# A change to a kernel

A Trainium2 kernel in raw Bass for eight cores. Each change is traced through the code before it is run; then its result is given, and at the end why.

## The inputs

From the reference program:

~~~python
D_MODEL = 2048
BATCH = 8
SEQ = 2048
DEPTH = 1
CHUNK = 128
A_WIDTH = D_MODEL
A_GROUPS = 8
A_GROUP_DIM = A_WIDTH // A_GROUPS
B_HEADS = 8
B_HEAD_DIM = D_MODEL // B_HEADS // 2
B_QK = B_HEADS * 2 * B_HEAD_DIM
B_V = B_HEADS * 2 * B_HEAD_DIM
Q_BLOCK = 128
EPS = 1e-6
SUBLN_EPS = 1e-5
SPLIT_SIZES = (A_WIDTH, A_WIDTH, A_WIDTH, B_QK, B_QK, B_V, B_V, D_MODEL, D_MODEL)
IN_COLS = sum(SPLIT_SIZES)
SPLIT_POINTS = tuple(int(v) for v in np.cumsum(SPLIT_SIZES)[:-1])
def setup_inputs(seed: int = 0) -> dict:
    key = jax.random.key(seed)
    ks = jax.random.split(key, 20)
    f32 = jnp.float32
    L = DEPTH
    nrm = lambda k, shape, s: jax.random.normal(k, shape, f32) * s
    return {
        "x": jax.random.normal(ks[0], (BATCH, SEQ, D_MODEL), f32),
        "c": jax.random.normal(ks[1], (BATCH, D_MODEL), f32),
        "w_ada": nrm(ks[2], (L, D_MODEL, 3 * D_MODEL), 0.5 * D_MODEL ** -0.5),
        "b_ada": nrm(ks[3], (L, 3 * D_MODEL), 0.01),
        "norm_gain": 1.0 + nrm(ks[4], (L, D_MODEL), 0.02),
        "w_in": nrm(ks[5], (L, D_MODEL, IN_COLS), D_MODEL ** -0.5),
        "ln_v_gain": 1.0 + nrm(ks[6], (L, A_WIDTH), 0.02),
        "ln_v_bias": nrm(ks[7], (L, A_WIDTH), 0.01),
        "w_spatial": nrm(ks[8], (L, A_GROUPS, CHUNK, CHUNK), CHUNK ** -0.5),
        "b_spatial": 1.0 + nrm(ks[9], (L, A_GROUPS, CHUNK), 0.02),
        "lambda_q1": nrm(ks[10], (L, B_HEAD_DIM), 0.1),
        "lambda_k1": nrm(ks[11], (L, B_HEAD_DIM), 0.1),
        "lambda_q2": nrm(ks[12], (L, B_HEAD_DIM), 0.1),
        "lambda_k2": nrm(ks[13], (L, B_HEAD_DIM), 0.1),
        "subln_gain": 1.0 + nrm(ks[14], (L, 2 * B_HEAD_DIM), 0.02),
        "w_branch_a": nrm(ks[15], (L, A_WIDTH, D_MODEL), A_WIDTH ** -0.5),
        "w_branch_b": nrm(ks[16], (L, B_V, D_MODEL), B_V ** -0.5),
        "w_out": nrm(ks[17], (L, D_MODEL, D_MODEL), D_MODEL ** -0.5),
        "final_norm_gain": 1.0 + nrm(ks[18], (D_MODEL,), 0.02),
    }
~~~

## The kernel

This version passes the check below. Parts that the changes do not touch are left out, as marked.

~~~python
import math
from contextlib import ExitStack
import numpy as np
import concourse.bass as bass
import concourse.mybir as mybir
from concourse.bass_utils import run_bass_kernel_spmd
F32 = mybir.dt.float32
BF16 = mybir.dt.bfloat16
AF = mybir.ActivationFunctionType
ALU = mybir.AluOpType
AX = mybir.AxisListType
LAM_INIT = 0.8 - 0.6 * math.exp(-0.3 * 0)
EPS = 1e-6
SUBLN_EPS = 1e-5
def build_program(S, D):
    NT = S // 128
    NB = S // 512
    DC = D // 128
    ND = D // 512
    H = D // 256
    G = D // 256
    NR = H * NT
    assert S == 2048 and D == 2048
    nc = bass.Bass("TRN2", target_bir_lowering=False)
    def din(name, shape):
        return nc.dram_tensor(name, list(shape), F32, kind="ExternalInput").ap()
# ... lines 27 to 46 left out
    y = nc.dram_tensor("y", [S, D], F32, kind="ExternalOutput").ap()
    yaT = nc.dram_tensor("yaT", [D, S], BF16, kind="Internal").ap()
    ybT = nc.dram_tensor("ybT", [D, S], BF16, kind="Internal").ap()
    sgT = [nc.dram_tensor("sgT%d" % i, [D, S], BF16, kind="Internal").ap() for i in range(2)]
    mT = nc.dram_tensor("mT", [D, S], BF16, kind="Internal").ap()
# ... lines 52 to 54 left out
    BASE = 16512
    RH = BASE
    RG = RH + 65536
    X = RG + 32768
    C = X + 101728
    def at(name, shape, dt, off):
        return nc.alloc_sbuf_tensor_at(name, list(shape), dt, offset=off)
# ... lines 62 to 64 left out
    dist = at("dist", [128, S], F32, C)
    ident_b = at("ident_b", [128, 128], BF16, C + 8192)
# ... lines 67 to 88 left out
    V = [at("V%d" % i, [128, NT, 256], BF16, X + 8192 * i) for i in range(2)]
    gz = at("gz", [128, NT, 256], BF16, X + 16384)
    Sb = [[at("Sb%d%d" % (i, c), [128, S], F32, X + 24576 + 8192 * (2 * i + c)) for c in range(2)] for i in range(2)]
    Eb = [[t[:].bitcast(BF16) for t in p] for p in Sb]
    wT = [at("wT%d" % i, [128, S], BF16, X + 57344 + 4096 * i) for i in range(2)]
    qT = at("qT", [128, 2, S], BF16, X + 65536)
    kT = [at("kT%d" % i, [128, 2, S], BF16, X + 73728 + 8192 * i) for i in range(2)]
    ybst = [at("ybst%d" % i, [128, 2, 512], BF16, X + 90112 + 2048 * i) for i in range(2)]
    tz = [at("tz%d" % i, [128, 256], F32, X + 94208 + 1024 * i) for i in range(2)]
    zt = [at("zt%d" % i, [128, 256], F32, X + 96256 + 1024 * i) for i in range(2)]
    yn = [at("yn%d" % i, [128, 256], BF16, X + 98304 + 512 * i) for i in range(2)]
# ... lines 100 to 109 left out
    gst = [at("gst%d" % i, [128, S], BF16, X + 73728 + 4096 * i) for i in range(2)]
    gstp = [gst[i // 4][:, (i % 4) * 512:(i % 4 + 1) * 512] for i in range(8)]
    XY = at("XY", [128, NT, D], BF16, X)
# ... lines 113 to 149 left out
    NXO = len(xo)
    KQ = [("K", c, tb) for tb in range(NB) for c in range(2)] + [("Q", c, tb) for tb in range(NB) for c in range(2)]
    groups = []
    for tb in range(NB):
        groups += [("K", 0, 0, tb), ("K", 0, 1, tb), ("Q", 0, 0, tb), ("Q", 0, 1, tb)]
    for s in range(NR):
        h, t = divmod(s, NT)
        for q in range(2):
            if t < 8:
                groups.append(("VZ", h, 0, 2 * t + q))
            elif h + 1 < H:
                kind, c, tb = KQ[2 * (t - 8) + q]
                groups.append((kind, h + 1, c, tb))
            else:
                groups.append(("G", 0) + divmod(2 * (t - 8) + q, NB))
    groups += [("G", 1, jj, tb) for jj in range(4) for tb in range(NB)]
    gnum = {gr: n for n, gr in enumerate(groups)}
    nkq, nvz, ngf = [0], [0], [0]
    for gr in groups:
        nkq.append(nkq[-1] + (gr[0] in ("K", "Q")))
        nvz.append(nvz[-1] + (gr[0] == "VZ"))
        ngf.append(ngf[-1] + (gr[0] == "G"))
    def step_groups(s):
        return list(range(16 + 2 * s, 18 + 2 * s)) if s < NR else []
    piece = {}
    for R in range(NR):
        for c in range(2):
            for b in range((R % NT) // 4 + 1):
                piece[(R, c, b)] = len(piece)
    NP_ = len(piece)
    fill = {}
    for s in range(NR + 4):
        if 0 <= s - 3 < NR:
            fill[("y", s - 3)] = len(fill)
        if 0 <= s - 1 < NR:
            for b in range((s - 1) % NT // 8 + 1):
                fill[("w", s - 1, b)] = len(fill)
    def last_fill(R):
        return fill[("w", R, R % NT // 8)]
    jobs = []
    for h in range(H):
        jobs += [("KQ", h), ("VZ", h)]
    jobs += [("G", 0), ("G", 1)]
    jobs += [("V", i) for i in range(ND)]
    jobs += [("A", i) for i in range(D // 256)]
    jobs += [("G", 2), ("ada", 0), ("G", 3), ("ada", 1), ("G", 4), ("ada", 2), ("G", 5), ("ada", 3), ("G", 6), ("G", 7)]
    jobs += [("M", i) for i in range(D // 256)]
    jobs += [("WO", 0), ("WO", 1)]
    jnum = {j: n for n, j in enumerate(jobs)}
    gjobs = jobs[jnum[("G", 2)]:jnum[("M", 0)]]
    landed = []
    total = [0, 0]
    for n, (kind, i) in enumerate(jobs):
        total[n % 2] += 32 if kind in ("KQ", "VZ", "A", "M") else 16
        landed.append(total[n % 2])
    assert jnum[("WO", 0)] % 2 == 0
    with ExitStack() as g:
        def sem(name):
            return g.enter_context(nc.semaphore(name))
        psall = g.enter_context(nc.psum_tensor("psall", [128, 8, 512], F32))
        ps = [psall[:, i, :] for i in range(8)]
        psb = psall[:].bitcast(BF16)
        s_ring = [sem("ring%d_landed" % i) for i in range(2)]
        s_c1 = sem("first_consts_landed")
# ... lines 214 to 233 left out
        s_kq = sem("kq_copied")
        s_vza = sem("v_copied_z_tanh")
        s_zop = sem("z_silu")
        s_gz = sem("z_gain")
        s_gfa = sem("gate_fill_tanh")
        s_gfd = sem("gate_fill_done")
        s_S = sem("score_sums")
        s_ttr = sem("score_biased")
        s_min = sem("score_row_max")
        s_exp = sem("score_exp")
        s_r = sem("map_ratio")
        s_w = sem("maps_combined")
        s_tb = sem("blocks_transposed")
        s_tev = sem("blocks_copied")
        s_pv = sem("pv_sums")
        s_o2 = sem("o_squares")
        s_pl = sem("o_meansq_pool")
        s_rsl = sem("o_rstd")
        s_y = sem("yb_normed")
        s_ybst = [sem("yb%d_stored" % i) for i in range(2)]
        s_wsp = sem("spatial_landed")
        s_wtri = sem("spatial_masked")
        s_wtr = sem("spatial_transposed")
        s_wcp = sem("spatial_f32")
        s_wcb = sem("spatial_bf16")
        s_wsum = sem("spatial_sums")
# ... lines 260 to 271 left out
        s_gev = sem("g_sigmoid")
        s_gst = [sem("sg%d_stored" % i) for i in range(2)]
        s_gsp = [sem("sgp%d_stored" % i) for i in range(8)]
        s_scB = sem("silu_c_wide")
# ... lines 276 to 313 left out
        def wsrc(w, c0, n):
            return w[:, c0:c0 + n].rearrange("(k p) n -> p k n", p=128)
        def load_slab(pool, n):
# ... lines 317 to 328 left out
            else:
# ... lines 330 to 333 left out
                elif kind == "A":
                    lo, hi = wsrc(w_in, i * 256, 256), wsrc(w_in, 2 * D + i * 256, 256)
                else:
                    lo, hi = wsrc(w_a, i * 256, 256), wsrc(w_b, i * 256, 256)
                pool.dma_start(out=slab[s][:, :, 0:256], in_=lo).then_inc(s_ring[s], 16)
                pool.dma_start(out=slab[s][:, :, 256:512], in_=hi).then_inc(s_ring[s], 16)
        def xbuf(tt):
            return tt % 4 if tt < 8 else 4 + tt % 2
        def xuse(tt):
            return tt // 4 + 1 if tt < 8 else (tt - 8) // 2 + 1
        slopes = [2.0 ** (-8.0 * (i + 1) / H) for i in range(H)]
        qscale = 1.0 / math.sqrt(128.0)
        with nc.Block() as block:
            @block.sync
            def _(sp):
# ... lines 349 to 351 left out
                def load_x(tt):
                    sp.dma_start(out=xt[xbuf(tt)][:], in_=x[tt * 128:(tt + 1) * 128, :]).then_inc(s_xt[xbuf(tt)], 16)
                for k in range(DC):
# ... lines 355 to 358 left out
                    if k == 1:
                        sp.dma_start(out=lvec[:], in_=lamv.partition_broadcast(128)).then_inc(s_c2, 16)
                        sp.dma_start(out=G2h[:], in_=sublng.partition_broadcast(128)).then_inc(s_c2, 16)
                        sp.dma_start(out=dist[:], in_=c_dist).then_inc(s_c2, 16)
                        sp.dma_start(out=lng_s[:], in_=lngT).then_inc(s_c2, 16)
                        sp.dma_start(out=lnb_s[:], in_=lnbT).then_inc(s_c2, 16)
                    if k % 2 == 1:
                        tt = k // 2
                        if tt >= 4:
                            sp.wait_ge(s_xs, tt - 3)
                        load_x(tt)
                sp.wait_ge(s_wcd, DC)
                sp.wait_ge(s_wca, DC)
                for tt in range(8, NT):
                    if tt >= 10:
                        sp.wait_ge(s_xs, tt - 1)
                    load_x(tt)
                for gq in range(NB * H):
                    h, tb = divmod(gq, NB)
                    sp.wait_ge(s_tev, fill[("y", 4 * gq + 3)] + 1)
                    sp.dma_start(out=ybT[h * 256:(h + 1) * 256, tb * 512:(tb + 1) * 512].rearrange("(e p) t -> p e t", p=128),
                                 in_=ybst[gq % 2][:]).then_inc(s_ybst[gq % 2], 16)
                    if gq in (NB * H - 3, NB * H - 2):
                        for n_ in (0, 1) if gq == NB * H - 3 else (2, 3):
                            sp.wait_ge(s_gfd, 4 * (n_ + 1))
                            sp.dma_start(out=sgT[0][n_ * 128:(n_ + 1) * 128, :], in_=gst[n_ % 2][:]).then_inc(s_gst[n_ % 2], 16)
                sp.wait_ge(s_S, NP_)
                sp.dma_start(out=wtmp[:], in_=w_sp.rearrange("g t s -> t g s")).then_inc(s_wsp, 16)
                sp.dma_start(out=tril[:], in_=c_tril).then_inc(s_wsp, 16)
                sp.dma_start(out=ident_f[:], in_=c_ident).then_inc(s_wsp, 16)
                sp.dma_start(out=BSt[:], in_=b_sp.partition_broadcast(128)).then_inc(s_wsp, 16)
                for n_ in range(4, 8):
                    sp.wait_ge(s_gfd, 4 * (n_ + 1))
                    sp.dma_start(out=sgT[0][n_ * 128:(n_ + 1) * 128, :], in_=gst[n_ % 2][:]).then_inc(s_gst[n_ % 2], 16)
                for c in range(DC):
                    sp.wait_ge(s_uzd, 12 * (c + 1))
                    sp.dma_start(out=yaT[c * 128:(c + 1) * 128, :], in_=yst[c % 2][:]).then_inc(s_yast[c % 2], 16)
                sp.dma_start(out=gate_bc[:], in_=b_adaG.partition_broadcast(128)).then_inc(s_gb0, 16)
# ... lines 397 to 400 left out
                for n_ in range(8, 28):
                    sp.wait_ge(s_gev, 4 * (n_ - 7))
                    f_, r_ = divmod(n_, DC)
                    sp.dma_start(out=sgT[f_][r_ * 128:(r_ + 1) * 128, :], in_=gst[n_ % 2][:]).then_inc(s_gst[n_ % 2], 16)
                for i in range(2):
                    sp.wait_ge(s_ybst[i], 16 * (NB * H // 2))
                for tb in range(NB):
                    for jj in range(4):
                        q = 4 * tb + jj
                        r_ = 12 + jj
                        sp.wait_ge(s_gev, 80 + q + 1)
                        sp.dma_start(out=sgT[1][r_ * 128:(r_ + 1) * 128, tb * 512:(tb + 1) * 512],
                                     in_=gstp[q % 8]).then_inc(s_gsp[q % 8], 16)
                    sp.dma_start(out=yb_s[tb][:], in_=ybTv[:, :, tb * 512:(tb + 1) * 512]).then_inc(s_yl[tb], 16)
                for i in range(2):
                    sp.wait_ge(s_gst[i], 16 * 14)
                stores = []
                for hh in range(2 * DC):
                    n_, hf = divmod(hh, 2)
                    if hh == 24:
                        for i in range(8):
# ... lines 422 to 424 left out
                    for f2 in range(2):
                        sp.dma_start(out=sg_s[f2][hh % 2][:], in_=sgT[f2][n_ * 128:(n_ + 1) * 128, hf * 1024:(hf + 1) * 1024]
                                     ).then_inc(s_sg[hh % 2], 16)
                    if hf == 1 and n_ >= 1:
                        for tb in range(1, NB):
                            q = 3 * (n_ - 1) + tb - 1
# ... lines 431 to 438 left out
                def load_xo(tt):
                    sp.dma_start(out=xo[tt % NXO][:], in_=x[tt * 128:(tt + 1) * 128, :]).then_inc(s_xo[tt % NXO], 16)
                def store_y(tt):
                    sp.wait_ge(s_on, tt + 1)
                    sp.dma_start(out=y[tt * 128:(tt + 1) * 128, :], in_=xo[tt % NXO][:]).then_inc(s_yo[tt % NXO], 16)
# ... lines 444 to 461 left out
            def _(pool):
                load_slab(pool, 0)
                pool.dma_start(out=ident_b[:], in_=c_ident).then_inc(s_idb, 16)
                pool.wait_ge(s_mh, 1)
                for tt in range(NT):
# ... lines 467 to 471 left out
                def gain(n):
                    m = nvz[n]
                    kind, h, _z, tt = groups[n]
                    pool.wait_ge(s_zop, m + 1)
                    if h:
                        pool.wait_ge(s_y, NT * (h - 1) + tt + 1)
                    pool.tensor_tensor(out=gz[:, tt, :], in0=zt[m % 2][:], in1=G2h[:], op=ALU.mult).then_inc(s_gz, 1)
                pool.wait_ge(s_lam, 5)
                for s in range(NR + 2):
# ... lines 481 to 488 left out
                    R = s - 2
# ... lines 490 to 510 left out
                for i in range(2):
                    pool.wait_ge(s_gst[i], 16 * 14)
                for n_ in range(DC):
                    if n_ % 2 == 0:
# ... lines 515 to 532 left out
                def residual(u, tt, cb):
                    pool.wait_ge(s_xo[tt % NXO], 16 * (tt // NXO + 1))
                    pool.wait_ge(s_tm, u + 1)
                    pool.tensor_tensor(out=xo[tt % NXO][:, cb * 512:(cb + 1) * 512], in0=xo[tt % NXO][:, cb * 512:(cb + 1) * 512],
                                       in1=tm[u % 2][:], op=ALU.add).then_inc(s_res, 1)
                def out_rstd(tt):
                    pool.wait_ge(s_ovar, tt + 1)
                    pool.tensor_tensor(out=r2[:, tt:tt + 1], in0=v2[:, tt:tt + 1], in1=mhalf[:, 0:1], op=ALU.pow).then_inc(s_ors, 1)
# ... lines 541 to 549 left out
            def _(pe):
# ... lines 551 to 571 left out
                def project(n):
                    gr = groups[n]
                    kind = gr[0]
                    if n >= 2:
                        was = groups[n - 2][0]
                        if was == "VZ":
                            pe.wait_ge(s_zop, nvz[n - 2] + 1)
                        elif was == "G":
                            pe.wait_ge(s_gfa, ngf[n - 2] + 1)
                        else:
                            pe.wait_ge(s_kq, nkq[n - 2] + 1)
                    j = jnum[("KQ", gr[1])] if kind in ("K", "Q") else jnum[(kind, gr[1])]
                    pe.wait_ge(s_ring[j % 2], landed[j])
                    sl = slab[j % 2]
                    p_ = ps[n % 2]
                    for k in range(DC):
                        if kind == "VZ":
                            tb, r = divmod(gr[3], 4)
                            ins = pe.matmul(p_, lhsT=hT[:, tb, k, r * 128:(r + 1) * 128], rhs=sl[:, k, :],
                                            start=(k == 0), stop=(k == DC - 1))
                        else:
                            off = {"Q": 0, "K": 256, "G": 0}[kind] + gr[2] * 128
                            ins = pe.matmul(p_, lhsT=sl[:, k, off:off + 128], rhs=hT[:, gr[3], k, :],
                                            start=(k == 0), stop=(k == DC - 1))
                        if k == DC - 1:
                            ins.then_inc(s_pg, 1)
                        yield
# ... lines 599 to 601 left out
                for tb in range(NB):
# ... lines 603 to 605 left out
                    for q in range(4):
                        for i, _m in enumerate(project(4 * tb + q)):
                            if i % 4 == 3 and tb + 1 < NB:
                                quad(nq)
                                nq += 1
                def scores(R, c, b):
                    h, tt = divmod(R, NT)
                    p = piece[(R, c, b)]
                    n = min(512, (tt + 1) * 128 - 512 * b)
                    if b == 0 and c == 0:
                        need = max(gnum[("Q", h, 1, tt // 4)], gnum[("K", h, 1, tt // 4)])
                        pe.wait_ge(s_kq, nkq[need] + 1)
                    if p >= 3:
                        pe.wait_ge(s_ttr, p - 2)
                    pe.matmul(ps[2 + p % 3][:, 0:n], lhsT=qT[:, c, tt * 128:(tt + 1) * 128],
                              rhs=kT[h % 2][:, c, 512 * b:512 * b + n], start=True, stop=True).then_inc(s_S, 1)
                def turn_w(R):
                    tt = R % NT
                    pe.wait_ge(s_w, R + 1)
                    for b in range(tt // 8 + 1):
                        u = fill[("w", R, b)]
                        if u >= 2:
                            pe.wait_ge(s_tev, u - 1)
                        for j in range(8 * b, min(8 * b + 8, tt + 1)):
                            ins = pe.transpose(psb[:, 5 + u % 2, (j % 8) * 128:(j % 8 + 1) * 128],
                                               Eb[R % 2][0][:, j * 128:(j + 1) * 128], ident_b[:])
                        ins.then_inc(s_tb, 1)
                def weigh(R):
                    h, tt = divmod(R, NT)
                    pe.wait_ge(s_tev, last_fill(R) + 1)
                    pe.wait_ge(s_vza, NT * h + tt + 1)
                    if R >= 1:
                        pe.wait_ge(s_y, R)
                    for j in range(tt + 1):
                        ins = pe.matmul(ps[7][:, 0:256], lhsT=wT[R % 2][:, j * 128:(j + 1) * 128], rhs=V[h % 2][:, j, :],
                                        start=(j == 0), stop=(j == tt))
                    ins.then_inc(s_pv, 1)
                def turn_y(R):
                    u = fill[("y", R)]
                    pe.wait_ge(s_y, R + 1)
                    pe.wait_ge(s_tev, u - 1)
                    for e2 in range(2):
                        ins = pe.transpose(psb[:, 5 + u % 2, e2 * 128:(e2 + 1) * 128], yn[R % 2][:, e2 * 128:(e2 + 1) * 128], ident_b[:])
                    ins.then_inc(s_tb, 1)
                pe.wait_ge(s_c2, 5 * 16)
                for s in range(NR + 4):
                    ns = step_groups(s)
                    run = iter([m for n in ns for m in (n,) * 1])
                    gens = [project(n) for n in ns]
                    for slot in range(8):
                        c, b = divmod(slot, 4)
                        if s < NR and b <= (s % NT) // 4:
                            scores(s, c, b)
                        if slot == 1 and 0 <= s - 3 < NR:
                            turn_y(s - 3)
                        if slot == 3 and 0 <= s - 2 < NR:
                            weigh(s - 2)
                        if slot == 6 and 0 <= s - 1 < NR:
                            turn_w(s - 1)
                        if gens:
                            for _m in range(4):
                                next(gens[slot // 4], None)
                    for gn in gens:
                        for _m in gn:
                            pass
                    if NR <= s < NR + 4:
                        for n in range(gnum[("G", 1, s - NR, 0)], gnum[("G", 1, s - NR, 0)] + 4):
                            for _m in project(n):
                                pass
                pe.wait_ge(s_gfa, 32)
                pe.wait_ge(s_tev, len(fill))
                for i in range(ND):
                    n = jnum[("V", i)]
                    pe.wait_ge(s_ring[n % 2], landed[n])
                    for tt in range(NT):
                        gq = i * NT + tt
                        if gq >= 6:
                            pe.wait_ge(s_vev, gq - 5)
                        for k in range(DC):
                            ins = pe.matmul(ps[gq % 6], lhsT=hT[:, tt // 4, k, (tt % 4) * 128:(tt % 4 + 1) * 128],
                                            rhs=slab[n % 2][:, k, :], start=(k == 0), stop=(k == DC - 1))
                        ins.then_inc(s_vmm, 1)
                        if gq == 4:
# ... lines 689 to 701 left out
                def uz_bank(it, q):
                    gq = 6 * it + q
                    if gq >= 8:
                        it0, q0 = divmod(gq - 8, 6)
                        if q0 < 4:
                            pe.wait_ge(s_uza, 4 * it0 + q0 + 1)
                        else:
                            pe.wait_ge(s_uzd, 6 * it0 + 3 * (q0 - 4) + 1)
                    return ps[gq % 8]
                for c in range(DC):
                    i, ci = divmod(c, 2)
                    n = jnum[("A", i)]
                    pe.wait_ge(s_ring[n % 2], landed[n])
                    for hf in range(2):
                        it = 2 * c + hf
                        for q in range(4):
                            off = ci * 128 + (256 if q >= 2 else 0)
                            p_ = uz_bank(it, q)
                            for k in range(DC):
# ... lines 721 to 781 left out
                def output(u, tt, cb):
                    if u >= 8:
                        pe.wait_ge(s_tm, u - 7)
                    for k in range(DC):
                        ins = pe.matmul(ps[u % 8], lhsT=m_s[tt // 4][:, k, (tt % 4) * 128:(tt % 4 + 1) * 128],
                                        rhs=wo_s[cb][:, k, :], start=(k == 0), stop=(k == DC - 1))
                    ins.then_inc(s_omm, 1)
# ... lines 789 to 801 left out
            def _(act):
                act.wait_ge(s_c1, 3 * 16)
                act.activation(out=scb[:], in_=cs[:], func=AF.Silu).then_inc(s_scb, 1)
                def square(tt):
                    act.wait_ge(s_xt[xbuf(tt)], 16 * xuse(tt))
                    act.activation(out=xs_all[:, tt, :], in_=xt[xbuf(tt)][:], func=AF.Square,
                                   accum_out=ss[:, tt:tt + 1]).then_inc(s_sq, 1)
                for k in range(DC):
                    act.wait_ge(s_wch[k % 4], 16 * (k // 4 + 1))
                    if k >= 2:
                        act.wait_ge(s_ada, k - 1)
                    act.activation(out=wbf[k % 2][:, D:2 * D], in_=wch[k % 4][:, D:2 * D], func=AF.Copy).then_inc(s_wca, 1)
                    if k % 2 == 1:
                        square(k // 2)
                    if k == 3:
                        act.wait_ge(s_lam, 2)
                        act.activation(out=ld[:, 2:4], in_=ld[:, 0:2], func=AF.Exp).then_inc(s_lexp, 1)
                def h_odd(n):
                    tb, k = divmod(n, DC)
                    act.wait_ge(s_tp, n + 1)
                    act.activation(out=hT[:, tb, k, :], in_=psb[:, 2 + n % 4, 0:512], func=AF.Identity,
                                   scale=Acoef[:, k:k + 1], bias=modT[:, k:k + 1]).then_inc(s_ha, 1)
                def evac(n):
                    kind = groups[n][0]
                    p_ = ps[n % 2]
                    if kind == "VZ":
                        _k, h, _z, tt = groups[n]
                        m = nvz[n]
                        if m >= 2:
                            act.wait_ge(s_zop, m - 1)
                        act.wait_ge(s_pg, n + 1)
                        act.activation(out=V[h % 2][:, tt, :], in_=p_[:, 0:256], func=AF.Copy)
                        act.activation(out=tz[m % 2][:], in_=p_[:, 256:512], func=AF.Tanh, scale=0.5).then_inc(s_vza, 1)
                    elif kind == "G":
                        m = ngf[n]
                        if m >= 2:
                            act.wait_ge(s_gfd, m - 1)
                        act.wait_ge(s_pg, n + 1)
                        act.activation(out=gft[m % 2][:], in_=p_, func=AF.Tanh, scale=0.5).then_inc(s_gfa, 1)
                    else:
                        _k, h, c, tb = groups[n]
                        act.wait_ge(s_pg, n + 1)
                        if kind == "K":
                            act.activation(out=kT[h % 2][:, c, tb * 512:(tb + 1) * 512], in_=p_, func=AF.Copy).then_inc(s_kq, 1)
                        else:
                            act.activation(out=qT[:, c, tb * 512:(tb + 1) * 512], in_=p_, func=AF.Copy,
                                           scale=-qscale).then_inc(s_kq, 1)
                act.wait_ge(s_mod, 2)
# ... lines 850 to 856 left out
                            h_odd(nq + 2)
                            nq += 4
                        evac(4 * tb + q)
                        if tb < 2:
                            square(8 + 4 * tb + q)
                def exponent(R, c):
                    tt = R % NT
                    n = (tt + 1) * 128
                    i = R % 2
                    act.wait_ge(s_min, 2 * R + c + 1)
                    act.activation(out=Eb[i][c][:, 0:n], in_=Sb[i][c][:, 0:n], func=AF.Exp, scale=-1.0,
                                   bias=nm[:, i, c:c + 1], accum_out=lsum[:, i, c:c + 1]).then_inc(s_exp, 1)
                def copy_y(R):
                    u = fill[("y", R)]
                    gq = R // 4
                    if R % 4 == 0 and gq >= 2:
                        act.wait_ge(s_ybst[gq % 2], 16 * (gq // 2))
                    act.wait_ge(s_tb, u + 1)
                    act.activation(out=ybst[gq % 2][:, :, (R % 4) * 128:(R % 4 + 1) * 128],
                                   in_=psb[:, 5 + u % 2, 0:256].rearrange("p (e t) -> p e t", e=2), func=AF.Copy).then_inc(s_tev, 1)
                def copy_w(R):
                    tt = R % NT
                    for b in range(tt // 8 + 1):
                        u = fill[("w", R, b)]
                        n = min(1024, (tt + 1) * 128 - 1024 * b)
                        if R >= 2 and b == 0:
                            act.wait_ge(s_pv, R - 1)
                        act.wait_ge(s_tb, u + 1)
                        act.activation(out=wT[R % 2][:, 1024 * b:1024 * b + n], in_=psb[:, 5 + u % 2, 0:n], func=AF.Copy).then_inc(s_tev, 1)
                def o_square(R):
                    i = R % 2
                    act.wait_ge(s_pv, R + 1)
                    act.activation(out=sqj[:], in_=ps[7][:, 0:256], func=AF.Square, scale=rl[:, i, 0:1],
                                   accum_out=ssq[:, i:i + 1]).then_inc(s_o2, 1)
                for s in range(NR + 4):
                    ns = step_groups(s)
                    if 0 <= s - 1 < NR:
                        exponent(s - 1, 1)
                    if 0 <= s - 3 < NR:
                        copy_y(s - 3)
                    if ns:
                        evac(ns[0])
                    if s < NR:
                        exponent(s, 0)
                    if 0 <= s - 2 < NR:
                        o_square(s - 2)
                    if 0 <= s - 1 < NR:
                        copy_w(s - 1)
                    if ns:
                        evac(ns[1])
                    if s >= NR:
                        n0 = gnum[("G", 1, s - NR, 0)]
                        for n in range(n0, n0 + 4):
                            evac(n)
                act.wait_ge(s_y, NR)
                act.wait_ge(s_gfd, 32)
                def v_square(tt):
                    act.wait_ge(s_vev, (ND - 1) * NT + tt + 1)
                    if tt:
                        act.wait_ge(s_gsq, tt)
                    act.activation(out=junk[:], in_=XY[:, tt, :], func=AF.Square, accum_out=gsq[:, tt:tt + 1]).then_inc(s_gsq, 1)
                for i in range(2):
                    act.wait_ge(s_ybst[i], 16 * (NB * H // 2))
                for i in range(ND):
                    for tt in range(NT):
                        gq = i * NT + tt
                        act.wait_ge(s_vmm, gq + 1)
                        act.activation(out=XY[:, tt, i * 512:(i + 1) * 512], in_=ps[gq % 6], func=AF.Gelu_apprx_tanh,
                                       accum_out=gsum[:, tt * ND + i:tt * ND + i + 1]).then_inc(s_vev, 1)
                        if i == 0 and tt in (6, 7):
                            q = tt - 6
                            act.wait_ge(s_wcp, q + 1)
                            act.activation(out=wsT[:, 4 * q:4 * q + 4, :], in_=ps[6 + q].rearrange("p (g t) -> p g t", g=4),
                                           func=AF.Copy).then_inc(s_wcb, 1)
                        if i == ND - 1 and tt >= 1:
                            v_square(tt - 1)
                v_square(NT - 1)
                for it in range(2 * DC):
                    for q in range(4):
# ... lines 936 to 938 left out
                        if q < 2:
                            if it:
                                act.wait_ge(s_uzd, 6 * (it - 1) + 3 * j + 3)
                            act.activation(out=gu[j][:], in_=p_, func=AF.Gelu_apprx_tanh).then_inc(s_uza, 1)
                        else:
                            act.activation(out=sz[j][:], in_=p_, func=AF.Silu).then_inc(s_uza, 1)
                for i in range(2):
                    act.wait_ge(s_gst[i], 16 * 4)
                for gq in range(96):
                    if gq < 80:
                        n_, tb = 8 + gq // 4, gq % 4
                        if tb == 0:
                            act.wait_ge(s_gst[n_ % 2], 16 * (n_ // 2))
                        dst = gst[n_ % 2][:, tb * 512:(tb + 1) * 512]
                    else:
                        q = gq - 80
                        if q == 0:
                            for i in range(2):
                                act.wait_ge(s_gst[i], 16 * 14)
                        if q >= 8:
                            act.wait_ge(s_gsp[q % 8], 16)
                        dst = gstp[q % 8]
                    act.wait_ge(s_gmm, gq + 1)
                    act.activation(out=dst, in_=ps[gq % 7], func=AF.Sigmoid).then_inc(s_gev, 1)
                for tt in range(NT):
                    act.wait_ge(s_res, ND * (tt + 1) if tt >= 4 else 13 + tt)
                    if tt:
                        act.wait_ge(s_osq, tt)
                    act.activation(out=junk2[:], in_=xo[tt % NXO][:], func=AF.Square, accum_out=s2[:, tt:tt + 1]).then_inc(s_osq, 1)
            @block.vector
            def _(dve):
                dve.memset(mhalf[:], -0.5).then_inc(s_mh, 1)
                def scale_x(tt):
                    dve.wait_ge(s_sq, tt + 1)
                    dve.tensor_scalar(out=ss[:, tt:tt + 1], in0=ss[:, tt:tt + 1], scalar1=1.0 / D, scalar2=EPS,
                                      op0=ALU.mult, op1=ALU.add).then_inc(s_var, 1)
                    dve.wait_ge(s_rstd, tt + 1)
                    dve.tensor_scalar(out=xs_all[:, tt, :], in0=xt[xbuf(tt)][:], scalar1=rstd[:, tt:tt + 1],
                                      scalar2=None, op0=ALU.mult).then_inc(s_xs, 1)
                for k in range(DC):
# ... lines 979 to 981 left out
                    dve.tensor_copy(out=wbf[k % 2][:, 0:D], in_=wch[k % 4][:, 0:D]).then_inc(s_wcd, 1)
                    if k % 2 == 0 and k >= 2:
                        scale_x(k // 2 - 1)
                    if k == 2:
# ... lines 986 to 1008 left out
                def h_even(n):
                    tb, k = divmod(n, DC)
                    dve.wait_ge(s_tp, n + 1)
                    dve.tensor_scalar(out=hT[:, tb, k, :], in0=psb[:, 2 + n % 4, 0:512], scalar1=Acoef[:, k:k + 1],
                                      scalar2=modT[:, k:k + 1], op0=ALU.mult, op1=ALU.add).then_inc(s_hd, 1)
                for n in range(0, DC, 2):
                    h_even(n)
                for tb in range(NB - 1):
                    nq = DC * (tb + 1)
                    for q in range(4):
                        h_even(nq)
                        h_even(nq + 2)
                        nq += 4
                        if tb < 2:
                            scale_x(8 + 4 * tb + q)
                def bias_max(R, c):
                    h, tt = divmod(R, NT)
                    i = R % 2
                    if c == 0 and R >= 2:
                        dve.wait_ge(s_tb, last_fill(R - 2) + 1)
                    for b in range(tt // 4 + 1):
                        p = piece[(R, c, b)]
                        n = min(512, (tt + 1) * 128 - 512 * b)
                        x0 = 512 * b - 128 * tt + S - 128
                        dve.wait_ge(s_S, p + 1)
                        dve.scalar_tensor_tensor(
                            out=Sb[i][c][:, 512 * b:512 * b + n], in0=dist[:, x0:x0 + n], scalar=slopes[h], in1=ps[2 + p % 3][:, 0:n],
                            op0=ALU.mult, op1=ALU.add).then_inc(s_ttr, 1)
                    dve.wait_ge(s_ttr, p + 1)
                    dve.tensor_reduce(out=nm[:, i, c:c + 1], in_=Sb[i][c][:, 0:(tt + 1) * 128], axis=AX.X,
                                      op=ALU.min).then_inc(s_min, 1)
                def combine(R):
                    n = (R % NT + 1) * 128
                    i = R % 2
                    dve.wait_ge(s_exp, 2 * R + 2)
                    dve.reciprocal(out=rl[:, i, :], in_=lsum[:, i, :]).then_inc(s_r, 1)
                    dve.wait_ge(s_r, 2 * R + 1)
                    dve.scalar_tensor_tensor(out=rr[:, i:i + 1], in0=rl[:, i, 1:2], scalar=neglam[:, 0:1], in1=lsum[:, i, 0:1],
                                             op0=ALU.mult, op1=ALU.mult).then_inc(s_r, 1)
                    dve.wait_ge(s_r, 2 * R + 2)
                    dve.scalar_tensor_tensor(out=Eb[i][0][:, 0:n], in0=Eb[i][1][:, 0:n], scalar=rr[:, i:i + 1], in1=Eb[i][0][:, 0:n],
                                             op0=ALU.mult, op1=ALU.add).then_inc(s_w, 1)
                def finish(n):
                    m = nvz[n]
# ... lines 1053 to 1058 left out
                    elif groups[n][0] == "G":
                        _k, sl, jj, tb = groups[n]
                        m = ngf[n]
                        n_ = 4 * sl + jj
                        dve.wait_ge(s_gfa, m + 1)
                        if tb == 0 and n_ >= 2:
                            dve.wait_ge(s_gst[n_ % 2], 16 * (n_ // 2))
                        dve.tensor_scalar(out=gst[n_ % 2][:, tb * 512:(tb + 1) * 512], in0=gft[m % 2][:], scalar1=0.5, scalar2=0.5,
                                          op0=ALU.mult, op1=ALU.add).then_inc(s_gfd, 1)
                def normed(R):
                    h, tt = divmod(R, NT)
                    i = R % 2
                    dve.wait_ge(s_rsl, R + 1)
                    dve.wait_ge(s_gz, R + 1)
                    if R >= 2:
                        dve.wait_ge(s_tb, fill[("y", R - 2)] + 1)
                    dve.scalar_tensor_tensor(out=yn[i][:], in0=ps[7][:, 0:256], scalar=rsl[:, i:i + 1], in1=gz[:, tt, :],
                                             op0=ALU.mult, op1=ALU.mult).then_inc(s_y, 1)
                dve.wait_ge(s_lam, 5)
                for s in range(NR + 4):
                    if s < NR:
                        bias_max(s, 0)
                    for n in step_groups(s - 1)[1:] if s else []:
                        finish(n)
                    if 0 <= s - 1 < NR:
                        combine(s - 1)
                    if s < NR:
                        bias_max(s, 1)
# ... lines 1087 to 1164 left out
                def gated(u, cb):
                    if u >= 2:
                        dve.wait_ge(s_res, u - 1)
                    dve.wait_ge(s_omm, u + 1)
                    dve.tensor_tensor(out=tm[u % 2][:], in0=ps[u % 8], in1=gate_bc[:, cb * 512:(cb + 1) * 512],
                                      op=ALU.mult).then_inc(s_tm, 1)
                def out_norm(tt):
                    dve.wait_ge(s_osq, tt + 1)
                    dve.tensor_scalar(out=v2[:, tt:tt + 1], in0=s2[:, tt:tt + 1], scalar1=1.0 / D, scalar2=EPS,
                                      op0=ALU.mult, op1=ALU.add).then_inc(s_ovar, 1)
                    dve.wait_ge(s_ors, tt + 1)
                    dve.scalar_tensor_tensor(out=xo[tt % NXO][:], in0=xo[tt % NXO][:], scalar=r2[:, tt:tt + 1], in1=fng_bc[:],
                                             op0=ALU.mult, op1=ALU.mult).then_inc(s_on, 1)
# ... lines 1178 to 1188 left out
def _consts():
    ident = np.eye(128, dtype=np.float32)
    tril = np.tril(np.ones((128, 128), dtype=np.float32))
    p = np.arange(128)[:, None]
    xx = np.arange(2048)[None, :] - 1920
    dist = np.where(xx <= p, (p - xx).astype(np.float32), np.float32(1e30)).astype(np.float32)
    return ident, tril, dist
def make_in_maps(inp, S, D):
    B = inp["x"].shape[0]
    f = lambda a: np.ascontiguousarray(np.asarray(a, dtype=np.float32))
    colT = lambda v: f(np.asarray(v).reshape(-1, 128).T)
    ident, tril, dist = _consts()
# ... lines 1201 to 1220 left out
_CACHE = {}
def kernel(**inputs):
    x = np.asarray(inputs["x"])
    B, S, D = x.shape
    key = (S, D)
    if key not in _CACHE:
        _CACHE[key] = build_program(S, D)
    nc = _CACHE[key]
    in_maps = make_in_maps(inputs, S, D)
    res = run_bass_kernel_spmd(nc, in_maps, core_ids=list(range(B)))
    return np.stack([np.asarray(r["y"], dtype=np.float32) for r in res.results], axis=0)
~~~

## The check

Each version is built for the chip and then run in the instruction-level simulator with its race detector on. The run must end, and the outputs must be finite and agree with the reference within bounds. A version can fail by a data race, a semaphore race, a deadlock, NaN or inf, wrong values, a read of memory that it has not written, or a refusal by the build. The simulator fills memory that was never written with NaN and refuses most reads of bytes that still belong to an earlier tile.

## Change 1, to the kernel above

~~~diff
--- before.py
+++ after.py
@@ -177,15 +177,7 @@
             for b in range((R % NT) // 4 + 1):
                 piece[(R, c, b)] = len(piece)
     NP_ = len(piece)
-    fill = {}
-    for s in range(NR + 4):
-        if 0 <= s - 3 < NR:
-            fill[("y", s - 3)] = len(fill)
-        if 0 <= s - 1 < NR:
-            for b in range((s - 1) % NT // 8 + 1):
-                fill[("w", s - 1, b)] = len(fill)
-    def last_fill(R):
-        return fill[("w", R, R % NT // 8)]
+    NSB = 5
     jobs = []
     for h in range(H):
         jobs += [("KQ", h), ("VZ", h)]
@@ -243,8 +235,8 @@
         s_exp = sem("score_exp")
         s_r = sem("map_ratio")
         s_w = sem("maps_combined")
-        s_tb = sem("blocks_transposed")
-        s_tev = sem("blocks_copied")
+        s_wt = [sem("w%d_turned" % i) for i in range(2)]
+        s_yt = [sem("y%d_turned" % i) for i in range(2)]
         s_pv = sem("pv_sums")
         s_o2 = sem("o_squares")
         s_pl = sem("o_meansq_pool")
@@ -373,15 +365,35 @@
                     if tt >= 10:
                         sp.wait_ge(s_xs, tt - 1)
                     load_x(tt)
-                for gq in range(NB * H):
-                    h, tb = divmod(gq, NB)
-                    sp.wait_ge(s_tev, fill[("y", 4 * gq + 3)] + 1)
-                    sp.dma_start(out=ybT[h * 256:(h + 1) * 256, tb * 512:(tb + 1) * 512].rearrange("(e p) t -> p e t", p=128),
-                                 in_=ybst[gq % 2][:]).then_inc(s_ybst[gq % 2], 16)
-                    if gq in (NB * H - 3, NB * H - 2):
-                        for n_ in (0, 1) if gq == NB * H - 3 else (2, 3):
-                            sp.wait_ge(s_gfd, 4 * (n_ + 1))
-                            sp.dma_start(out=sgT[0][n_ * 128:(n_ + 1) * 128, :], in_=gst[n_ % 2][:]).then_inc(s_gst[n_ % 2], 16)
+                for s in range(NR + 2):
+                    R = s
+                    if R < NR:
+                        n = (R % NT + 1) * 128
+                        sp.wait_ge(s_w, R + 1)
+                        if R >= 2:
+                            sp.wait_ge(s_pv, R - 1)
+                        sp.dma_start_transpose(out=wT[R % 2][:, 0:n].rearrange("p (j t) -> p j t", t=128),
+                                               in_=Eb[R % 2][0][:, 0:n]).then_inc(s_wt[R % 2], 16)
+                    R = s - 1
+                    if 0 <= R < NR:
+                        gq = R // 4
+                        sp.wait_ge(s_y, R + 1)
+                        if R % 4 == 0 and gq >= 2:
+                            sp.wait_ge(s_ybst[gq % 2], 16 * (gq // 2))
+                        sp.dma_start_transpose(out=ybst[gq % 2][:, :, (R % 4) * 128:(R % 4 + 1) * 128],
+                                               in_=yn[R % 2][:]).then_inc(s_yt[R % 2], 16)
+                    R = s - 2
+                    if R >= 0 and R % 4 == 3:
+                        gq = R // 4
+                        h, tb = divmod(gq, NB)
+                        for i in range(2):
+                            sp.wait_ge(s_yt[i], 32 * (gq + 1))
+                        sp.dma_start(out=ybT[h * 256:(h + 1) * 256, tb * 512:(tb + 1) * 512].rearrange("(e p) t -> p e t", p=128),
+                                     in_=ybst[gq % 2][:]).then_inc(s_ybst[gq % 2], 16)
+                        if gq in (NB * H - 3, NB * H - 2):
+                            for n_ in (0, 1) if gq == NB * H - 3 else (2, 3):
+                                sp.wait_ge(s_gfd, 4 * (n_ + 1))
+                                sp.dma_start(out=sgT[0][n_ * 128:(n_ + 1) * 128, :], in_=gst[n_ % 2][:]).then_inc(s_gst[n_ % 2], 16)
                 sp.wait_ge(s_S, NP_)
                 sp.dma_start(out=wtmp[:], in_=w_sp.rearrange("g t s -> t g s")).then_inc(s_wsp, 16)
                 sp.dma_start(out=tril[:], in_=c_tril).then_inc(s_wsp, 16)
@@ -615,24 +627,13 @@
                     if b == 0 and c == 0:
                         need = max(gnum[("Q", h, 1, tt // 4)], gnum[("K", h, 1, tt // 4)])
                         pe.wait_ge(s_kq, nkq[need] + 1)
-                    if p >= 3:
-                        pe.wait_ge(s_ttr, p - 2)
-                    pe.matmul(ps[2 + p % 3][:, 0:n], lhsT=qT[:, c, tt * 128:(tt + 1) * 128],
+                    if p >= NSB:
+                        pe.wait_ge(s_ttr, p - NSB + 1)
+                    pe.matmul(ps[2 + p % NSB][:, 0:n], lhsT=qT[:, c, tt * 128:(tt + 1) * 128],
                               rhs=kT[h % 2][:, c, 512 * b:512 * b + n], start=True, stop=True).then_inc(s_S, 1)
-                def turn_w(R):
-                    tt = R % NT
-                    pe.wait_ge(s_w, R + 1)
-                    for b in range(tt // 8 + 1):
-                        u = fill[("w", R, b)]
-                        if u >= 2:
-                            pe.wait_ge(s_tev, u - 1)
-                        for j in range(8 * b, min(8 * b + 8, tt + 1)):
-                            ins = pe.transpose(psb[:, 5 + u % 2, (j % 8) * 128:(j % 8 + 1) * 128],
-                                               Eb[R % 2][0][:, j * 128:(j + 1) * 128], ident_b[:])
-                        ins.then_inc(s_tb, 1)
                 def weigh(R):
                     h, tt = divmod(R, NT)
-                    pe.wait_ge(s_tev, last_fill(R) + 1)
+                    pe.wait_ge(s_wt[R % 2], 16 * (R // 2 + 1))
                     pe.wait_ge(s_vza, NT * h + tt + 1)
                     if R >= 1:
                         pe.wait_ge(s_y, R)
@@ -640,13 +641,6 @@
                         ins = pe.matmul(ps[7][:, 0:256], lhsT=wT[R % 2][:, j * 128:(j + 1) * 128], rhs=V[h % 2][:, j, :],
                                         start=(j == 0), stop=(j == tt))
                     ins.then_inc(s_pv, 1)
-                def turn_y(R):
-                    u = fill[("y", R)]
-                    pe.wait_ge(s_y, R + 1)
-                    pe.wait_ge(s_tev, u - 1)
-                    for e2 in range(2):
-                        ins = pe.transpose(psb[:, 5 + u % 2, e2 * 128:(e2 + 1) * 128], yn[R % 2][:, e2 * 128:(e2 + 1) * 128], ident_b[:])
-                    ins.then_inc(s_tb, 1)
                 pe.wait_ge(s_c2, 5 * 16)
                 for s in range(NR + 4):
                     ns = step_groups(s)
@@ -656,12 +650,8 @@
                         c, b = divmod(slot, 4)
                         if s < NR and b <= (s % NT) // 4:
                             scores(s, c, b)
-                        if slot == 1 and 0 <= s - 3 < NR:
-                            turn_y(s - 3)
                         if slot == 3 and 0 <= s - 2 < NR:
                             weigh(s - 2)
-                        if slot == 6 and 0 <= s - 1 < NR:
-                            turn_w(s - 1)
                         if gens:
                             for _m in range(4):
                                 next(gens[slot // 4], None)
@@ -673,7 +663,8 @@
                             for _m in project(n):
                                 pass
                 pe.wait_ge(s_gfa, 32)
-                pe.wait_ge(s_tev, len(fill))
+                pe.wait_ge(s_ttr, NP_)
+                pe.wait_ge(s_y, NR)
                 for i in range(ND):
                     n = jnum[("V", i)]
                     pe.wait_ge(s_ring[n % 2], landed[n])
@@ -866,23 +857,6 @@
                     act.wait_ge(s_min, 2 * R + c + 1)
                     act.activation(out=Eb[i][c][:, 0:n], in_=Sb[i][c][:, 0:n], func=AF.Exp, scale=-1.0,
                                    bias=nm[:, i, c:c + 1], accum_out=lsum[:, i, c:c + 1]).then_inc(s_exp, 1)
-                def copy_y(R):
-                    u = fill[("y", R)]
-                    gq = R // 4
-                    if R % 4 == 0 and gq >= 2:
-                        act.wait_ge(s_ybst[gq % 2], 16 * (gq // 2))
-                    act.wait_ge(s_tb, u + 1)
-                    act.activation(out=ybst[gq % 2][:, :, (R % 4) * 128:(R % 4 + 1) * 128],
-                                   in_=psb[:, 5 + u % 2, 0:256].rearrange("p (e t) -> p e t", e=2), func=AF.Copy).then_inc(s_tev, 1)
-                def copy_w(R):
-                    tt = R % NT
-                    for b in range(tt // 8 + 1):
-                        u = fill[("w", R, b)]
-                        n = min(1024, (tt + 1) * 128 - 1024 * b)
-                        if R >= 2 and b == 0:
-                            act.wait_ge(s_pv, R - 1)
-                        act.wait_ge(s_tb, u + 1)
-                        act.activation(out=wT[R % 2][:, 1024 * b:1024 * b + n], in_=psb[:, 5 + u % 2, 0:n], func=AF.Copy).then_inc(s_tev, 1)
                 def o_square(R):
                     i = R % 2
                     act.wait_ge(s_pv, R + 1)
@@ -892,16 +866,12 @@
                     ns = step_groups(s)
                     if 0 <= s - 1 < NR:
                         exponent(s - 1, 1)
-                    if 0 <= s - 3 < NR:
-                        copy_y(s - 3)
                     if ns:
                         evac(ns[0])
                     if s < NR:
                         exponent(s, 0)
                     if 0 <= s - 2 < NR:
                         o_square(s - 2)
-                    if 0 <= s - 1 < NR:
-                        copy_w(s - 1)
                     if ns:
                         evac(ns[1])
                     if s >= NR:
@@ -1025,14 +995,14 @@
                     h, tt = divmod(R, NT)
                     i = R % 2
                     if c == 0 and R >= 2:
-                        dve.wait_ge(s_tb, last_fill(R - 2) + 1)
+                        dve.wait_ge(s_wt[i], 16 * (R // 2))
                     for b in range(tt // 4 + 1):
                         p = piece[(R, c, b)]
                         n = min(512, (tt + 1) * 128 - 512 * b)
                         x0 = 512 * b - 128 * tt + S - 128
                         dve.wait_ge(s_S, p + 1)
                         dve.scalar_tensor_tensor(
-                            out=Sb[i][c][:, 512 * b:512 * b + n], in0=dist[:, x0:x0 + n], scalar=slopes[h], in1=ps[2 + p % 3][:, 0:n],
+                            out=Sb[i][c][:, 512 * b:512 * b + n], in0=dist[:, x0:x0 + n], scalar=slopes[h], in1=ps[2 + p % NSB][:, 0:n],
                             op0=ALU.mult, op1=ALU.add).then_inc(s_ttr, 1)
                     dve.wait_ge(s_ttr, p + 1)
                     dve.tensor_reduce(out=nm[:, i, c:c + 1], in_=Sb[i][c][:, 0:(tt + 1) * 128], axis=AX.X,
@@ -1071,7 +1041,7 @@
                     dve.wait_ge(s_rsl, R + 1)
                     dve.wait_ge(s_gz, R + 1)
                     if R >= 2:
-                        dve.wait_ge(s_tb, fill[("y", R - 2)] + 1)
+                        dve.wait_ge(s_yt[i], 16 * (R // 2))
                     dve.scalar_tensor_tensor(out=yn[i][:], in0=ps[7][:, 0:256], scalar=rsl[:, i:i + 1], in1=gz[:, tt, :],
                                              op0=ALU.mult, op1=ALU.mult).then_inc(s_y, 1)
                 dve.wait_ge(s_lam, 5)
~~~

### Trace

1. Hunks in order.
 - `fill` and `last_fill` go; `NSB = 5` arrives.
 - `s_tb`, `s_tev` become `s_wt[2]`, `s_yt[2]`.
 - SP: the 32-trip store loop becomes `range(NR + 2)`. It issues DMA transposes Eb→wT and yn→ybst, the ybT stores, and the first four sgT stores behind `s_gfd`.
 - PE: scores rotate over banks 2..6; `turn_w` and `turn_y` go; `weigh` waits on `s_wt`; the tail waits on `s_ttr` NP_ and `s_y` NR.
 - ACT: `copy_y`, `copy_w` and their calls go.
 - DVE: `bias_max` waits on `s_wt[i]`, reads `ps[2 + p % NSB]`; `normed` waits on `s_yt[i]`.

2. Legality of the transposes. Eb, yn, wT and ybst are bf16, 128 partitions, SBUF to SBUF, issued from SP. X = 16512+65536+32768 = 114816, a multiple of 32, and the slice offsets are multiples of 256 bytes. The Trainium skill (DMA: Bandwidth & Descriptors) wants HWDGE, a 2-byte dtype, partitions in multiples of 16, 32-byte alignment and an SBUF destination; these hold. That page warns of two transposing streams; both transposes here are on SP, one stream. The out shape [128, j, 128] against in [128, 128j] gives out[p,j,t] = in[t,128j+p], what the PE blocks gave. Whether the builder takes the 3-D out form is not shown on the page; nothing speaks against it.

3. Counts on `s_wt`. R=0 is the first increment on parity 0, and `weigh(0)` waits 16. R=2 is issued after `sp.wait_ge(s_pv, R - 1)`, that is weigh(0) done, and weigh(0) had waited for 16. So one DMA is in flight per semaphore, and 16 means all landed. `bias_max(R,0)` waits 16*(R//2), the count of R-2: for R=2, 16; for R=124, 16*62, where transposes 0,2,...,122 are 62. The counts agree.

4. Counts on `s_yt`. `normed(2)` waits 16, R=0's transpose. The store of gq waits 32*(gq+1) on both parities, two transposes each per gq. The y transpose of 4gq+4 is issued before that store, but only after normed(4gq+4), which itself waited for 32*(gq+1) on parity 0; no partial count can stand in. Its target is the other ybst, freed by `s_ybst` 16*((gq+1)//2), the count of store gq-1.

5. PSUM banks 5 and 6. Could score p=3 (R=1, c=1) hit bank 5 before the hT evacuation `psb[:, 2 + n % 4, 0:512]` has read it? Step 0 runs project(16), which waits `s_kq` for group 14. ACT takes evac(14) after its `h_odd` calls, and group 14 reads hT of tb=3, filled by the last quads. The lines that order those projections are left out, but the s_kq wait is printed and ACT is strict FIFO. Reuse within the ring waits `s_ttr` p-4, the reader of p-5. At the tail, `s_ttr` NP_ frees banks 2..6, `s_y` NR frees 7 and `s_gfa` 32 frees 0 and 1. Orders are in place.

6. X region after the loop. XY covers V, gz, Sb and wT; ACT waits `s_y` NR, which follows weigh(127) and hence its `s_wt`, and also all `s_ybst`. That closes the DMA reads of Eb and yn. The placement of wtmp and others is left out.

7. SP progress in the steady state. SP trip s waits `s_w` s+1 (combine(s), DVE step s+1), then `s_y` s for normed(s-1). The call of `normed` is in left-out lines. DVE step s+2 opens with `bias_max(s+2, 0)`, needing the w transpose of R=s, issued on trip s before the y wait. So SP may trail only this far: the transpose of R=s must be issued before DVE can pass the start of step s+2.

8. Does the gate store inside this loop respect that? `gq in (NB * H - 3, NB * H - 2)` is gq 29 and 30. For gq=29, R=119, so s=121. By then trip 121 has issued w transpose 121 and y transpose 120. It then waits `s_gfd` 4 and, for n_=1, `s_gfd` 8.

9. Who makes `s_gfd` 8? Fill groups lie in h=7, t=8..15, steps 120..127, index 2*(t-8)+q. The eighth, index 7, is t=11, q=1: step 123, the second of `step_groups(123)` = [262, 263]. DVE finishes it through `for n in step_groups(s - 1)[1:]` in step 124, after the line `bias_max(s, 0)` with s=124. `finish` is partly left out, but its G branch with the increment is printed.

10. What does `bias_max(124, 0)` wait for? `dve.wait_ge(s_wt[i], 16 * (R // 2))` is s_wt[0] ≥ 992, needing the transpose of R=122. That is issued on SP trip 122. SP is still on trip 121, at `s_gfd` 8. The cycle is SP `s_gfd` 8 → DVE group 263 → bias_max(124,0) → transpose 122 → SP. Could `s_gfd` 4 already stop it? Group index 3 is step 121, finished in step 122 behind bias_max(122,0), which needs transpose 120, already issued; that one passes. Could another increment supply the eighth? Groups are finished in order, and index 8 onward belongs to step 124 or later. No other printed line increments `s_gfd`.

11. In the version before, SP carried only stores here, with the transposes on PE and the copies on ACT, so SP blocking at `s_gfd` 8 held back nothing but a later ybst reuse. The move of the transposes onto SP turns that wait into a blocking one. The gq=30 trip (s=125, `s_gfd` 16, last group in step 127) has the same shape, met later.

12. Weighing: counts, banks and alignments check out, and the one open point is the builder's view of the 3-D transpose output. The circular wait at trip 121 depends on program order alone, so it should occur on every schedule. The forecast is that the run stops with SP at `s_gfd` 8 and DVE at `s_wt[0]` 992.

Verdict before the run: it deadlocks (chance of passing: 4 in 100).

### Result

The version deadlocked.

~~~text
DeadlockException: Deadlock detected!
simulate(): machine quiescent with 5 timeline(s) still parked — deadlock:
  Core 0: SP waits for DVE, DVE waits for SP.
  Core 0: SP is stuck at I-979 (EventSemaphore, just before kernel.py:396): gate_fill_done (Sem136) is 7 and must be >= 8. DVE I-26891 (TensorScalarPtr, kernel.py:1036) would add 1, but comes 12 instructions after I-26879, where DVE is stuck; 24 more instructions would add to it.
  Core 0: DVE is stuck at I-26879 (EventSemaphore, just before kernel.py:1004): w0_turned (Sem143) is 976 and must be >= 992. SP I-983 (DmaTransposeAnt, kernel.py:375) would add 16, but comes 4 instructions after I-979, where SP is stuck; 2 more instructions would add to it.
  Core 0: PE is stuck at I-11505 (EventSemaphore, just before kernel.py:641): w0_turned (Sem143) is 976 and must be >= 992. SP I-983 (DmaTransposeAnt, kernel.py:375) would add 16, but comes 4 instructions after I-979, where SP is stuck; 2 more instructions would add to it.
  Core 0: PL is stuck at I-2614 (EventSemaphore, just before kernel.py:505): o_squares (Sem148) is 122 and must be >= 123. ACT I-22367 (Activation, kernel.py:863) would add 1, but comes 5 instructions after I-22362, where ACT is stuck; 5 more instructions would add to it.
  Core 0: ACT is stuck at I-22362 (EventSemaphore, just before kernel.py:831): proj_sums (Sem130) is 264 and must be >= 265. PE I-11522 (Matmult, kernel.py:606) would add 1, but comes 17 instructions after I-11505, where PE is stuck; 23 more instructions would add to it.
~~~

## Trying a fix

Steps 8 to 10 found it: SP trip 121 holds at gate_fill_done 7 of 8, while DVE and PE need w0_turned 992 from the transpose of trip 122. Each gate store belongs on the trip whose s_w wait already implies its s_gfd count; the gq=30 pair is mended alike.

~~~diff
--- before.py
+++ after.py
@@ -375,4 +375,8 @@
                         sp.dma_start_transpose(out=wT[R % 2][:, 0:n].rearrange("p (j t) -> p j t", t=128),
                                                in_=Eb[R % 2][0][:, 0:n]).then_inc(s_wt[R % 2], 16)
+                        if R >= NR - 7 and R % 2 == 1:
+                            n_ = (R - NR + 7) // 2
+                            sp.wait_ge(s_gfd, 4 * (n_ + 1))
+                            sp.dma_start(out=sgT[0][n_ * 128:(n_ + 1) * 128, :], in_=gst[n_ % 2][:]).then_inc(s_gst[n_ % 2], 16)
                     R = s - 1
                     if 0 <= R < NR:
@@ -391,8 +395,4 @@
                         sp.dma_start(out=ybT[h * 256:(h + 1) * 256, tb * 512:(tb + 1) * 512].rearrange("(e p) t -> p e t", p=128),
                                      in_=ybst[gq % 2][:]).then_inc(s_ybst[gq % 2], 16)
-                        if gq in (NB * H - 3, NB * H - 2):
-                            for n_ in (0, 1) if gq == NB * H - 3 else (2, 3):
-                                sp.wait_ge(s_gfd, 4 * (n_ + 1))
-                                sp.dma_start(out=sgT[0][n_ * 128:(n_ + 1) * 128, :], in_=gst[n_ % 2][:]).then_inc(s_gst[n_ % 2], 16)
                 sp.wait_ge(s_S, NP_)
                 sp.dma_start(out=wtmp[:], in_=w_sp.rearrange("g t s -> t g s")).then_inc(s_wsp, 16)
~~~

Stores 0 to 3 now sit on trips 121, 123, 125 and 127. DVE finishes the last group of each before combine(R), whose s_w count SP has just awaited, so these waits cannot hold a later transpose. DVE needs the stores for groups 8 and 12 in steps 124 and 126, after they can be issued. Values, a race after the loop and reuse of left-out buffers remain unproved, a moderate risk. Chance of passing: 83 in 100.

The patched version passed the check.

The pass confirms the cause and bears out the transposes' values and layout; the patched version was not run on a chip. It cures the cycle and keeps the whole change. "the gq=30 pair is mended alike" overstates: the printed lines close no cycle at gq = 30, and no run tested that move alone. "DVE needs the stores for groups 8 and 12 in steps 124 and 126" leans on a left-out `finish` call.

## Why change 1 failed

The rule comes from the code and the message: a queue must not wait for work that needs an instruction later on the same queue. Before the change `bias_max` waited on `s_tb`, raised by PE, so the `s_gfd` waits on SP were harmless. A chip would hang too (not run): the cycle lies in program order, and the Trainium skill on debugging hangs names unsatisfiable semaphore waits.

The trace in hindsight. The forecast was right, and steps 8 to 10 decided it.

Step 11 has two false statements.
- "The gq=30 trip ... has the same shape": the sixteenth fill is finished in DVE step 128, where `if s < NR` skips `bias_max`. bias_max(127, 0) needs transpose 125, issued on trip 125 before that wait. The printed lines close no cycle there (not run in this form; the `normed` call is left out).
- "held back nothing but a later ybst reuse": `ybst` takes no new block after those of stores 30 and 31, and no copy into it waits for either store. Held were those stores, the sgT stores and the spatial loads behind them on SP, and also ACT's value stage, which first waits for every `s_ybst` count.

Steps 5 and 6 leaned partly on left-out lines; the patched version passed with those banks and regions as they were. The failing run had already built and reached transposes with the 3-D output form, settling step 2's doubt about the builder, and the pass bears out the layout it gives.

To carry over. When a change moves producing work such as transposes onto a queue that also waits for other work, check for every wait on that queue whether its increment depends on an instruction issued later on the same queue, at the last trips too.
